# A change to a kernel

A Trainium2 kernel in raw Bass. Each change is traced through the code before it is run; then its result is given, and at the end why.

## The inputs

From the reference program:

~~~python
D_MODEL = 1024
BATCH = 1
SEQ = 512
DEPTH = 1
HEAD_DIM = 64
A_HEADS = 4
IDX_HEADS = 8
IDX_DIM = 32
DSA_TOPK_MAX = 256
B_HEADS = 4
B_KV_HEADS = 2
WINDOW = 128
C_HEADS = 4
MOBA_BLOCK = 256
MOBA_TOPK = 3
MOBA_Q_CHUNK = 64
D_HEADS = 4
Q_BLOCK = 128
N_BRANCH = 4
BRANCH_WIDTH = 4 * HEAD_DIM
PEER_HEADS = 8
N_KEYS = 128
N_EXPERTS = N_KEYS * N_KEYS
PEER_QDIM = 128
PEER_TOPK = 16
PEER_CHUNK = 128
LN_EPS = 1e-5
NEG_INF = -1e30
DEEPNORM_ALPHA = (2 * DEPTH) ** 0.25
DEEPNORM_BETA = (8 * DEPTH) ** -0.25
IN_WIDTHS = (
    A_HEADS * HEAD_DIM, HEAD_DIM, HEAD_DIM,
    IDX_HEADS * IDX_DIM, IDX_DIM, IDX_HEADS,
    B_HEADS * HEAD_DIM, B_KV_HEADS * HEAD_DIM, B_KV_HEADS * HEAD_DIM,
    C_HEADS * HEAD_DIM, C_HEADS * HEAD_DIM, C_HEADS * HEAD_DIM,
    D_HEADS * HEAD_DIM, D_HEADS * HEAD_DIM, D_HEADS * HEAD_DIM,
    N_BRANCH * D_MODEL,
)
IN_COLS = sum(IN_WIDTHS)
V_COLUMN_GROUPS = (2, 8, 11, 14)
kernel_name = 'hybrid_dsa_swa_moba_stickbreak_peer'
def setup_inputs(seed: int = 0) -> dict:
    key = jax.random.key(seed)
    ks = jax.random.split(key, 13)
    nrm = lambda k, shape: jax.random.normal(k, shape, jnp.float32)
    x = nrm(ks[0], (BATCH, SEQ, D_MODEL))
    bounds = np.concatenate([[0], np.cumsum(IN_WIDTHS)])
    col_scale = np.ones((IN_COLS,), np.float32)
    for gi in V_COLUMN_GROUPS:
        col_scale[bounds[gi]:bounds[gi + 1]] = DEEPNORM_BETA
    w_in = nrm(ks[1], (DEPTH, D_MODEL, IN_COLS)) * (D_MODEL ** -0.5) * jnp.asarray(col_scale)
    w_branch = nrm(ks[2], (DEPTH, N_BRANCH, BRANCH_WIDTH, D_MODEL)) * (BRANCH_WIDTH ** -0.5 * DEEPNORM_BETA)
    w_out = nrm(ks[3], (DEPTH, D_MODEL, D_MODEL)) * (D_MODEL ** -0.5 * DEEPNORM_BETA)
    attn_sinks = 0.5 * nrm(ks[4], (DEPTH, B_HEADS))
    ln1_g = 1.0 + 0.02 * nrm(ks[5], (DEPTH, D_MODEL))
    ln1_b = 0.02 * nrm(ks[6], (DEPTH, D_MODEL))
    peer_wq = nrm(ks[7], (DEPTH, D_MODEL, PEER_HEADS * PEER_QDIM)) * (D_MODEL ** -0.5)
    peer_subkeys = nrm(ks[8], (DEPTH, PEER_HEADS, 2, N_KEYS, PEER_QDIM // 2)) * ((PEER_QDIM // 2) ** -0.5)
    peer_u = nrm(ks[9], (DEPTH, N_EXPERTS, D_MODEL)) * (D_MODEL ** -0.5 * DEEPNORM_BETA)
    peer_v = nrm(ks[10], (DEPTH, N_EXPERTS, D_MODEL)) * ((PEER_HEADS * PEER_TOPK) ** -0.5 * DEEPNORM_BETA)
    ln2_g = 1.0 + 0.02 * nrm(ks[11], (DEPTH, D_MODEL))
    ln2_b = 0.02 * nrm(ks[12], (DEPTH, D_MODEL))
    return {'x': x, 'w_in': w_in, 'w_branch': w_branch, 'w_out': w_out, 'attn_sinks': attn_sinks,
            'ln1_g': ln1_g, 'ln1_b': ln1_b, 'peer_wq': peer_wq, 'peer_subkeys': peer_subkeys,
            'peer_u': peer_u, 'peer_v': peer_v, 'ln2_g': ln2_g, 'ln2_b': ln2_b}
def setup_inputs(seed=0):
    import zlib
    import numpy as np
    out = dict(_drawn_inputs(seed))
    spreads = {}
    factors = {'attn_sinks': 8.0,
     'ln1_g': 2.697,
     'ln1_b': 2.731,
     'peer_wq': 4.89,
     'peer_subkeys': 4.872,
     'peer_u': 5.183,
     'peer_v': 4.875,
     'ln2_g': 2.827,
     'ln2_b': 2.887}
    for name, (base, spread) in spreads.items():
        noise = np.random.default_rng([zlib.crc32(name.encode()), seed]).standard_normal(out[name].shape)
        drawn = base * np.exp(spread * noise) if base else spread * noise
        out[name] = jnp.asarray(drawn.astype(out[name].dtype))
    for name, factor in factors.items():
        out[name] = (out[name] * factor).astype(out[name].dtype)
    return out
~~~

## The kernel

This version passes the check below. Parts that the changes do not touch are left out, as marked.

~~~python
import concourse.bass as bass
from concourse import mybir
F32 = mybir.dt.float32
F32R = mybir.dt.float32r
U32 = mybir.dt.uint32
BF16 = mybir.dt.bfloat16
ALU = mybir.AluOpType
ACT = mybir.ActivationFunctionType
P = 128
S = 512
NT = S // P
DM = 1024
KC = DM // P
HD = 64
SCALE = HD ** -0.5
NH = 4
IH, ID = 8, 32
IDX_SCALE = (IH * ID) ** -0.5
TOPK = 128
EH, EK = 8, 16
NK = 128
ALPHA = 2.0 ** 0.25
EPS = 1e-5
BIG = 1.0e30
UNSEEN = -2.0e38
TAKEN = -3.0e38
SLOPES = [2.0 ** (-8.0 * i / 12) for i in range(1, 13)]
N_IDX = 3
N_FIRST = N_IDX + 6
N_FILL = 29
N_ATT = N_FIRST + N_FILL
N_MERGE = 24
U_OUT = N_ATT + N_MERGE
U_WQ = U_OUT + KC
U_EXP = U_WQ + KC
U_VAL = U_EXP + P
U_END = U_VAL + P
RAW = 4
HI_AHEAD = 3
WARM = 16
LO_AHEAD = 2
TOK = 32
BANK_EXP = N_ATT + 16
DT = S - P
NB = DT // TOK
N_QUAD = DT // 4
MARKED = 8
N_MARK = DT // MARKED
PIECES = 3
FIRST_UNITS, ROUTE_UNITS, MARK_UNITS = 16, 14, 16
TAIL = FIRST_UNITS + 3 * (ROUTE_UNITS + MARK_UNITS)
ROUTE_DOTS, MARK_DOTS = (3, 6, 6), 30
U_SLOTS, V_SLOTS = 5, 6
FMA_START, FMA_END = 2, P - 12
KEPT = 8
GATE_GROUP, GELU_GROUP = 16, 4
def routed_at(j):
    return FIRST_UNITS + (j - 1) * (ROUTE_UNITS + MARK_UNITS)
def dots_before(b):
    return sum(ROUTE_DOTS[:b]) + MARK_DOTS * b
def dots_by(k):
    if k < FIRST_UNITS:
        return 0
    b, at = divmod(k - FIRST_UNITS, ROUTE_UNITS + MARK_UNITS)
    if k >= TAIL:
        return min(P, dots_before(3) + (P - dots_before(3)) * (k - TAIL + 1) // (P - TAIL - 4))
    if at < ROUTE_UNITS:
        return dots_before(b) + ROUTE_DOTS[b] * max(0, at - 6) // (ROUTE_UNITS - 7)
    return dots_before(b) + ROUTE_DOTS[b] + MARK_DOTS * (at - ROUTE_UNITS + 1) // MARK_UNITS
HEADS = [("C", h) for h in range(NH)] + [("D", h) for h in range(NH)] + \
        [("B", h) for h in (0, 2, 1, 3)] + [("A", h) for h in range(NH)]
Y_SLOT = {"A": 0, "B": 2, "C": 4, "D": 6}
SET = {"C": 0, "B": 0, "D": 6, "A": 6}
SLOPE = {"A": SLOPES[0::3], "B": SLOPES[1::3], "C": SLOPES[2::3]}
V_CHUNK = {"A": 0, "C": 1, "D": 3, "B": 5}
UNITS = [("proj", s) for s in (6, 7, 9)] + [("proj", s) for s in range(6)] + \
        [("proj", 6 + s) for s in range(6)] + [("gate", g) for g in (0, 1)] + \
        [("proj", s) for s in (0, 1, 2, 4)] + [("gate", g) for g in (2, 3, 4)] + \
        [("proj", s) for s in (6, 7, 8)] + [("gate", g) for g in range(5, 16)]
assert len(UNITS) == N_ATT
V_UNITS = {2: (9, 0), 7: (4, 1), 8: (5, 2), 13: (10, 3), 14: (11, 4), 20: (4, 5)}
QK_DONE = {"C": 7, "D": 13, "B": 20, "A": 27}
MERGE = []
for _c in range(KC):
    if _c >= NH:
        MERGE += [("gate", 4 * _c + _n) for _n in range(4)]
    MERGE.append(("branch", _c))
assert len(MERGE) == N_MERGE
Y_SPLIT = {25: (0, 1), 26: (2,), 27: (3,), 28: (4,), 29: (5,), 30: (6,)}
N_ITEM = 32
CHOICES = [3] * 8 + [1] * 8 + [2] * 8
assert sum(CHOICES) == 3 * TOPK // 8
V_ORDER = sorted(V_UNITS)
def filled_by(s):
    return 4 if s < -1 else KC + (KC * N_FILL - KC) * (s + 1) // N_ITEM
def units_in(s):
    return range(N_FIRST + (filled_by(s - 1) if s >= 0 else 0) // KC, N_FIRST + filled_by(s) // KC)
def kind_of(s):
    return HEADS[2 * (s // 4)][0]
def soft_item(s):
    return s if s < 8 else s - 8
def keys_of(kind, t):
    return (max(t - 1, 0) * P, (1 if t == 0 else 2) * P) if kind == "B" else (0, (t + 1) * P)
def row_at(kind, t):
    return 2 * P * t if kind == "B" else P * t * (t + 1) // 2
def col_at(kt):
    return S * kt - P * kt * (kt - 1) // 2
def peer_block(nc, xT, x_rows, w_units, u_units, v_rows, u_rows, sinks, ln1_g, ln1_b, subk, ln2_g, ln2_b,
               gelu_d, gate_d, out):
    base = 16512
    def at(name, kb, shape, dt=F32):
        return nc.alloc_sbuf_tensor_at(name, shape, dt, offset=base + int(kb * 1024))
    raw = at("raw", 0, [P, RAW, DM])
    w_hi = at("w_hi", 16, [P, RAW, DM], F32R)
# ... lines 115 to 117 left out
    R = 80
    projT = at("projT", R + 0, [P, 12, S])
    v_tok = at("v_tok", R + 24, [P, 6, NT, P])
    gates = at("gates", R + 36, [P, 16, S])
    y = at("y", R + 68, [P, 8, S])
    x_raw = at("x_raw", R + 68, [P, KC, S])
    row = [at(f"row{i}", R + 84 + 4 * i, [P, 2, S]) for i in range(2)]
    ls = [at(f"ls{i}", R + 92 + 4 * i, [P, 2, S]) for i in range(2)]
    bias = ls[0]
    colw = [at(f"colw{i}", R + 100 + 4 * i, [P, 2, S]) for i in range(2)]
    tmp = at("tmp", R + 108, [P, 2, S])
    dist = at("dist", R + 113, [P, S])
    dist_w = at("dist_w", R + 115, [P, 2 * P])
    dist_a = at("dist_a", R + 116, [P, 1280])
    ident = at("ident", R + 121, [P, P])
    neg_after = at("neg_after", R + 121.5, [P, P])
    neg_ones = at("neg_ones", R + 122, [P, P])
    hide = at("hide", R + 123, [P, P])
    unseen = at("unseen", R + 123.5, [P, P])
    iota = at("iota", R + 124, [P, P])
    small = at("small", R + 124.5, [P, 160])
    numbers = at("numbers", R + 125.25, [P, P, MARKED], BF16)
    mx, nbias, rsum, esink, rinv = (small[:, 8 * i:8 * i + 8].rearrange("p (a t) -> p a t", a=2) for i in range(5))
    top8 = small[:, 40:48]
    sink_t = small[:, 48:52]
    sink8 = small[:, 52:56]
    stats = small[:, 56:104].rearrange("p (t a s) -> p t a s", t=4, a=2)
    mean_var = small[:, 104:112].rearrange("p (t s) -> p t s", t=4)
    var_eps = small[:, 112:116]
    stdev = small[:, 116:120]
    rstd = small[:, 120:124]
    newton = small[:, 124:128]
    keep_hi = [at(f"keep_hi{i}", R + 52 + 4 * i, [P, 2, S], F32R) for i in range(2)]
    keep_lo = [at(f"keep_lo{i}", R + 60 + 4 * i, [P, 2, S], F32R) for i in range(2)]
    after_r = at("after_r", R + 112, [P, P], F32R)
    ones_r = at("ones_r", R + 112.5, [P, P], F32R)
    y_hi = [at(f"y_hi{g}", R + kb, [P, S], F32R) for g, kb in enumerate((32, 34, 0, 2, 4, 6, 8, 10))]
    y_lo = [at(f"y_lo{g}", R + kb, [P, S], F32R) for g, kb in enumerate((12, 14, 18, 20, 22, 26, 28, 30))]
    x_tok = at("x_tok", R + 68, [P, NT, DM])
    m_hi = at("m_hi", R + 84, [P, KC, S], F32R)
    m_lo = at("m_lo", R + 100, [P, KC, S], F32R)
    prod = [at("prod0", R + 24, [P, S]), at("prod1", R + 16, [P, S]),
            at("prod2", R + 116, [P, S]), at("prod3", R + 118, [P, S])]
    wq_hi = at("wq_hi", R + 36, [P, RAW, DM], F32R)
    wq_lo = at("wq_lo", R + 52, [P, RAW, DM], F32R)
    ln_g = at("ln_g", R + 0, [P, DM])
    ln_b = at("ln_b", R + 4, [P, DM])
    sk_raw = at("sk_raw", R + 8, [P, EH, 2 * NK])
    sk_hi = at("sk_hi", R + 16, [P, EH, 2 * NK], F32R)
    sk_lo = at("sk_lo", R + 24, [P, EH, 2 * NK], F32R)
    q_hi = at("q_hi", R + 84, [P, EH, S], F32R)
    q_lo = at("q_lo", R + 100, [P, EH, S], F32R)
    sub = at("sub", R + 36, [P, NT, 2 * EH * NK])
    cand = at("cand", R + 0, [P, EH, 10, 8])
    s_top = at("s_top", R + 8, [P, EH, 2, EK])
    i_top = at("i_top", R + 9, [P, EH, 2, EK], U32)
    c_top = at("c_top", R + 10, [P, EH, EK])
    c_pos = at("c_pos", R + 10.5, [P, EH, EK], U32)
    c_row = at("c_row", R + 11, [P, EH * EK])
    c_col = at("c_col", R + 11.5, [P, EH * EK])
    c_line, c_low, c_eight = (at(f"c_part{i}", R + 4 + 0.5 * i, [P, EH * EK], U32) for i in range(3))
    c_last, c_second, c_other = (at(f"c_part{i}", R + 4 + 0.5 * i, [P, EH * EK]) for i in range(3, 6))
    pick = at("pick", R + 12, [P, 3, P])
    marks = at("marks", R + 14.5, [P, 5, P], BF16)
    g_sum = at("g_sum", R + 15.75, [P, 2, EH])
    g_rest = at("g_rest", R + 120, [P, P])
    match = at("match", R + 28, [P, 2, P, MARKED], BF16)
    left = at("left", R + 16, [P, 2, P, MARKED], BF16)
    right = [at(f"right{i}", R + kb, [P, 2, P, MARKED], BF16) for i, kb in enumerate((20, 24, 2))]
    gelu_t = at("gelu_t", R + 32, [P, 2, DT])
    stage = [at(f"stage{i}", R + 84 + 16 * i, [P, P, TOK]) for i in range(2)]
    eid = at("eid", R + 121.5, [P, P], U32)
    g_own = at("g_own", R + 122, [P, P])
    h_own = at("h_own", R + 122.5, [P, P])
    w_own = at("w_own", R + 123, [P, P])
    u_got = [at(f"u_got{i}", R + kb, [P, DM]) for i, kb in enumerate((36, 40, 116, 44, 48))]
    v_got = [at(f"v_got{i}", R + 84 + 4 * i, [P, DM]) for i in range(V_SLOTS)]
    own = [at(f"own{i}", R + 108 + 4 * i, [P, DM]) for i in range(2)]
    gate_in = [at("gate_in0", R + 0, [P, NB, GATE_GROUP, TOK]), at("gate_in1", 48, [P, NB, GATE_GROUP, TOK])]
    gelu_in = [at(f"gelu_in{i}", R + 56 + 6 * i, [P, GELU_GROUP, DT]) for i in range(2)]
    gh_hi = at("gh_hi", R + 24, [P, 4, DT], F32R)
    gh_lo = at("gh_lo", R + 30, [P, 4, DT], F32R)
    gh = at("gh", R + 52, [P, 2, DT])
    ln2_gt = at("ln2_gt", 72, [P, DM])
    ln2_bt = at("ln2_bt", 76, [P, DM])
    ps = nc.alloc_psum_tensor("ps", [P, 8, S], F32)
    def sem(name):
        return nc.alloc_semaphore(name)
    const_in, kidx_in, xtok_in, ln_in, sk_in, ln2_in, out_done = (sem(n) for n in (
        "const_in", "kidx_in", "xtok_in", "ln_in", "sk_in", "ln2_in", "out_done"))
# ... lines 208 to 229 left out
    route_step, gexp_in, gexp_done, pick_set, pickT_full, pickT_set = (sem(n) for n in (
        "route_step", "gexp_in", "gexp_done", "pick_set", "pickT_full", "pickT_set"))
    match_set, right_set, gate_full, gate_read, marks_step, numbers_set = (sem(n) for n in (
        "match_set", "right_set", "gate_full", "gate_read", "marks_step", "numbers_set"))
    stage_out = [sem(f"stage_out{i}") for i in range(2)]
    eid_set, dot_done, own_gelu, fma_done, own_x = (sem(n) for n in (
# ... lines 236 to 242 left out
    def wait_lo(engine, n):
        if n < U_EXP + LO_AHEAD:
            engine.wait_ge(lo_done, n + 1)
        else:
            first = U_EXP + LO_AHEAD
            if n < first + P:
                engine.wait_ge(lo_pool, n - first + 1)
            else:
                engine.wait_ge(lo_dve, n - first - P + 1)
    def hi_of(n):
        return (wq_hi if U_WQ <= n < U_WQ + RAW else w_hi)[:, n % RAW, :]
    def lo_of(n):
        return (wq_lo if U_WQ <= n < U_WQ + RAW else w_lo)[:, n % RAW, :]
    def pair_slot(p):
        return Y_SLOT[HEADS[2 * p][0]] + p % 2
    def branch_bank(c, n):
        return ps[:, (2 + n if c >= NH else (7, 6, 4, 5)[n] if c % 2 else (2, 3, 0, 1)[n]), :]
    def merged(c):
        return prod[1][:] if c == KC - 1 else branch_bank(c, 3)
    def index_bank(s):
        return ps[:, 2 + s % 4, :]
    with nc.Block() as block:
        @block.sync
        def _(sp):
            def load_unit(n, src):
                if n >= RAW:
                    wait_lo(sp, n - RAW)
                sp.dma_start(raw[:, n % RAW, :], src).then_inc(raw_in[n % RAW], 16)
# ... lines 271 to 273 left out
            for n in range(1, RAW):
                load_unit(n, w_units[n])
            sp.dma_start(sink_t, sinks.to_broadcast([P, NH])).then_inc(const_in, 16)
            for n in range(RAW, U_OUT):
                load_unit(n, w_units[n])
# ... lines 279 to 283 left out
            sp.wait_ge(unit_done, U_OUT)
            sp.dma_start(ln_g[:], ln1_g.to_broadcast([P, DM])).then_inc(ln_in, 16)
            sp.dma_start(ln_b[:], ln1_b.to_broadcast([P, DM])).then_inc(ln_in, 16)
            sp.wait_ge(sk_zero, 1)
            for half in range(2):
# ... lines 289 to 292 left out
            def load_gates(g, part):
# ... lines 294 to 296 left out
                if g == 0:
                    half = GATE_GROUP // 2
                    first = (P - KEPT, 0)[part]
                    sp.dma_start(gate_in[slot][:, :, half * part:half * part + half, :],
                                 gate_d[:, :, first:first + half, :].rearrange("b p j t -> p b j t"))\
                        .then_inc(gate_back[slot], 16)
                else:
                    first = GATE_GROUP * g - KEPT
                    sp.dma_start(gate_in[slot][:, 3 * part:3 * part + 3, :, :],
                                 gate_d[3 * part:3 * part + 3, :, first:first + GATE_GROUP, :]
                                 .rearrange("b p j t -> p b j t")).then_inc(gate_back[slot], 16)
            def load_gelu(m):
                sp.wait_ge(gh_set, GELU_GROUP * (m - 1))
                for s in range(2):
                    sp.wait_ge(gelu_out[s], 16 * (2 * m - 2))
                first = GELU_GROUP * m - KEPT
                sp.dma_start(gelu_in[m % 2][:], gelu_d[:, first:first + GELU_GROUP, :])\
                    .then_inc(gelu_back[m % 2], 16)
            for j in range(P):
# ... lines 316 to 323 left out
            for j in range(P):
                load_unit(U_VAL + j, v_rows[:, (j - KEPT) % P, :])
                if j == 5:
                    sp.wait_ge(unit_done, U_VAL)
                    sp.dma_start(ln2_gt[:], ln2_g.to_broadcast([P, DM])).then_inc(ln2_in, 16)
                    sp.dma_start(ln2_bt[:], ln2_b.to_broadcast([P, DM])).then_inc(ln2_in, 16)
                if j % GELU_GROUP == 0 and j >= 8 and j // GELU_GROUP < P // GELU_GROUP:
                    load_gelu(j // GELU_GROUP)
# ... lines 332 to 344 left out
        def _(pool):
            step = [0]
            def link(ins):
                step[0] += 1
                ins.then_inc(const_step, 1)
                pool.wait_ge(const_step, step[0])
            def select(t, op, fill, base, pattern, mult):
                link(pool.affine_select(out=t, in_=t, compare_op=op, fill=fill, base=base, pattern=pattern,
                                        channel_multiplier=mult))
            def split_lo(n, in_loop=0):
                pool.wait_ge(hi_done, in_loop + n + 1)
                pool.tensor_tensor(lo_of(n), raw[:, n % RAW, :], hi_of(n).bitcast(F32),
                                   ALU.subtract).then_inc(lo_done, 1)
            def times_g(t, g_tile, norm_sem, done):
                pool.wait_ge(norm_sem, t + 1)
                pool.tensor_tensor(x_tok[:, t, :], x_tok[:, t, :], g_tile[:], ALU.mult).then_inc(done, 1)
            exact = dict(allow_small_or_imprecise_dtypes=True)
            link(pool.memset(ident[:], 0.0))
            select(ident[:], ALU.not_equal, 1.0, 0, [[-1, P]], 1)
            split_lo(0)
            link(pool.iota(dist[:], pattern=[[-1, S]], base=S - P, channel_multiplier=1, **exact))
            select(dist[:], ALU.is_ge, BIG, S - P, [[-1, S]], 1)
            link(pool.memset(unseen[:], 0.0))
            select(unseen[:], ALU.is_ge, UNSEEN, 0, [[-1, P]], 1)
            split_lo(1)
            link(pool.iota(dist_w[:], pattern=[[-1, 2 * P]], base=P, channel_multiplier=1, **exact))
            select(dist_w[:], ALU.is_ge, BIG, P, [[-1, 2 * P]], 1)
            select(dist_w[:], ALU.is_gt, BIG, 0, [[1, 2 * P]], -1)
            split_lo(2)
            link(pool.memset(hide[:], 0.0))
            select(hide[:], ALU.is_gt, -BIG, 0, [[1, P]], -1)
            split_lo(3)
            link(pool.memset(neg_after[:], -1.0))
            select(neg_after[:], ALU.is_gt, 0.0, 0, [[-1, P]], 1)
            link(pool.memset(neg_ones[:], -1.0))
            pool.iota(iota[:], pattern=[[1, P]], base=0, channel_multiplier=0, **exact).then_inc(consts, 1)
            pool.iota(numbers[:], pattern=[[1, P], [0, MARKED]], base=0, channel_multiplier=0, **exact)\
                .then_inc(numbers_set, 1)
            for n in range(4, U_EXP + LO_AHEAD):
                if n == U_WQ + RAW:
                    pool.wait_ge(sk_hi_set, 1)
                    pool.tensor_tensor(sk_lo[:], sk_raw[:], sk_hi[:].bitcast(F32), ALU.subtract)\
                        .then_inc(sk_lo_set, 1)
                if n == U_OUT + 4:
                    pool.wait_ge(unit_done, U_OUT)
                    pool.memset(sk_raw[:], 0.0).then_inc(sk_zero, 1)
                split_lo(n)
            def expert_lo(k):
                n = U_EXP + k + LO_AHEAD
                pool.wait_ge(hi_done, n + 1)
                pool.tensor_tensor(w_lo[:, n % RAW, :], raw[:, n % RAW, :], w_hi[:, n % RAW, :].bitcast(F32),
                                   ALU.subtract).then_inc(lo_pool, 1)
            def get_u(e):
                if e >= U_SLOTS:
                    pool.wait_ge(dot_done, e - U_SLOTS + 1)
                elif e == 3:
                    pool.wait_ge(pick_set, 2)
                pool.indirect_dma_start(
                    out=u_got[e % U_SLOTS][:], out_offset=None, in_=u_rows,
                    in_offset=bass.IndirectOffsetOnAxis(ap=eid[:, e:e + 1], axis=0)).then_inc(u_in[e % U_SLOTS], 16)
            def get_v(e):
                if e >= V_SLOTS:
                    pool.wait_ge(fma_done, e - V_SLOTS + 1)
                pool.indirect_dma_start(
                    out=v_got[e % V_SLOTS][:], out_offset=None, in_=v_rows.rearrange("p a d -> (p a) d"),
                    in_offset=bass.IndirectOffsetOnAxis(ap=eid[:, e:e + 1], axis=0)).then_inc(v_in[e % V_SLOTS], 16)
            got = [0]
            def rows_to(n):
                while got[0] < min(n, P):
                    get_u(got[0])
                    got[0] += 1
# ... lines 416 to 433 left out
        def _(act):
            def split_hi(n):
                act.wait_ge(raw_in[n % RAW], 16 * (n // RAW + 1))
                if U_WQ <= n < U_WQ + RAW:
                    act.wait_ge(prod_set, 4 * KC)
                elif U_WQ + RAW <= n < U_EXP:
                    act.wait_ge(unit_done, n - 2 * RAW + 1)
                elif n >= RAW:
                    act.wait_ge(unit_done, n - RAW + 1)
                act.activation(hi_of(n), raw[:, n % RAW, :], ACT.Copy).then_inc(hi_done, 1)
            def projected(n):
                kind, k = UNITS[n]
                act.wait_ge(unit_done, n + 1)
                act.activation(projT[:, k, :] if kind == "proj" else gates[:, k, :], ps[:, n % 2, :], ACT.Copy)\
                    .then_inc(bank_read, 1)
            def v_to_tokens(n):
                act.wait_ge(vt_full, V_ORDER.index(n) + 1)
                act.activation(v_tok[:, V_UNITS[n][1]], ps[:, n % 2, :].rearrange("p (t c) -> p t c", t=NT),
                               ACT.Copy).then_inc(vt_read, 1)
            def relu_scores(first):
                for s in range(first, first + 4):
                    act.wait_ge(score_full, s + 1)
                    if s >= 2:
                        act.wait_ge(idx_added, s - 1)
                    n = (s // IH + 2) * P
                    act.activation(tmp[:, s % 2, :n], index_bank(s)[:, :n], ACT.Relu, scale=IDX_SCALE)\
                        .then_inc(relu_done, 1)
# ... lines 461 to 481 left out
            def keep_high(s):
                n = keys_of("D", s % 4)[1]
                act.wait_ge(softplus_set, s - 8 + 1)
                if s - 8 >= 2:
                    act.wait_ge(t_full, s - 1)
                act.activation(keep_hi[s % 2][:, :, :n], row[s % 2][:, :, :n], ACT.Copy).then_inc(keep_hi_set, 1)
            def weights(s):
                n = keys_of(kind_of(s), s % 4)[1]
                if kind_of(s) != "D":
                    act.wait_ge(t_full, s + 1)
                    if s >= 2:
                        act.wait_ge(pv_done, 2 * (s - 1))
                    act.activation(colw[s % 2][:, :, :n], ps[:, 4:6, :n], ACT.Copy).then_inc(t_read_act, 1)
                else:
                    act.wait_ge(t_read_dve, s - 8 + 1)
                    act.activation(colw[s % 2][:, :, :n], colw[s % 2][:, :, :n], ACT.Exp).then_inc(weight_exp, 1)
            def unit(n):
                if n + HI_AHEAD < U_END:
                    split_hi(n + HI_AHEAD)
                projected(n)
# ... lines 502 to 545 left out
            def merged_high(c):
                act.wait_ge(merge_step, 3 * c + 3)
                act.activation(m_hi[:, c, :], merged(c), ACT.Copy).then_inc(m_hi_set, 1)
            late = 0
            for k, (kind, c) in enumerate(MERGE):
                n = N_ATT + k
                if k > 0:
                    split_hi(n + HI_AHEAD)
                    if MERGE[k - 1][0] == "branch":
                        merged_high(MERGE[k - 1][1])
                if kind == "gate":
                    act.wait_ge(unit_done, n + 1)
                    act.wait_ge(prod_set, 4 * (c // 4 - NH) + 4)
# ... lines 559 to 569 left out
            def root(t, var_sem, std_sem):
                act.wait_ge(var_sem, t + 1)
                act.activation(stdev[:, t:t + 1], var_eps[:, t:t + 1], ACT.Sqrt).then_inc(std_sem, 1)
            def hT_high(t):
                act.wait_ge(hT_full, t + 1)
                act.activation(tok_hi[:, :, t * P:(t + 1) * P],
                               ps[:, 2 * t:2 * t + 2, :].rearrange("p a (c q) -> p (a c) q", c=4), ACT.Copy)\
                    .then_inc(hT_hi, 1)
# ... lines 578 to 601 left out
            def gelu_of(j):
                act.wait_ge(unit_done, U_EXP + j + 1)
                kept = j - (P - KEPT)
                if kept >= 0:
                    to = gelu_in[kept // GELU_GROUP][:, kept % GELU_GROUP, :]
                    act.activation(to, ps[:, j % 2, 0:DT], ACT.Gelu).then_inc(bank_read, 1)
                else:
                    if j >= 2:
                        act.wait_ge(gelu_out[j % 2], 16 * (j // 2))
                    act.activation(gelu_t[:, j % 2, :], ps[:, j % 2, 0:DT], ACT.Gelu).then_inc(bank_read, 1)
                    act.wait_ge(bank_read, BANK_EXP + j + 1)
                    act.dma_start(gelu_d[:, j, :], gelu_t[:, j % 2, :]).then_inc(gelu_out[j % 2], 16)
            def expert_unit(j):
                split_hi(U_EXP + j + HI_AHEAD)
                gelu_of(j)
            def take_gates(q):
                body, quad = q // 8, q % 8
                act.wait_ge(gate_full, q + 1)
                if quad == 0 and body >= 2:
                    act.wait_ge(stage_out[body % 2], 16 * (body // 2))
                act.activation(stage[body % 2][:, :, 4 * quad:4 * quad + 4],
                               ps[:, 2 + q % 3, :].rearrange("p (t j) -> p j t", t=4), ACT.Copy).then_inc(gate_read, 1)
                if quad == 7:
                    store_gates(body)
            def store_gates(body):
                act.wait_ge(gate_read, 8 * body + 8)
                act.dma_start(gate_d[body].rearrange("p j t -> p (j t)"),
                              stage[body % 2][:].rearrange("p j t -> p (j t)")).then_inc(stage_out[body % 2], 16)
            def gate_exp(b):
                act.wait_ge(gexp_in, b + 1)
                act.activation(pick[:, 2, :], pick[:, 2, :], ACT.Exp).then_inc(gexp_done, 1)
# ... lines 633 to 650 left out
            def finish_norm(t):
                root(t, var2_set, std2_set)
                act.wait_ge(shift_set, t + 1)
                act.activation(x_tok[:, t, :], x_tok[:, t, :], ACT.Identity, scale=rstd[:, t:t + 1],
                               bias=newton[:, t:t + 1]).then_inc(norm2_set, 1)
            def gh_high(j):
                act.wait_ge(gh_set, j + 1)
                if j >= 4:
                    act.wait_ge(unit_done, U_VAL + j - 3)
                act.activation(gh_hi[:, j % 4, :], gh[:, j % 2, :], ACT.Copy).then_inc(gh_hi_set, 1)
# ... lines 661 to 680 left out
        def _(dve):
            step = [0]
            def link(ins):
                step[0] += 1
                ins.then_inc(dve_step, 1)
                dve.wait_ge(dve_step, step[0])
# ... lines 687 to 709 left out
            def choose_keys(r):
                t = r // (TOPK // 8) + 1
                n, o = (t + 1) * P, row_at("A", t)
                left_over = dist_a[:, o:o + n]
                link(dve.max(top8, left_over))
                link(dve.match_replace(left_over, top8, left_over, TAKEN))
                if r % (TOPK // 8) == TOPK // 8 - 1:
                    link(dve.tensor_scalar(left_over, left_over, 0.5 * (TAKEN + UNSEEN), BIG, ALU.is_gt, ALU.mult))
                    link(dve.tensor_tensor(left_over, left_over, dist[:, S - n:S], ALU.add))
# ... lines 719 to 779 left out
            def weights(s):
                if kind_of(s) != "D":
                    return
                n = keys_of("D", s % 4)[1]
                dve.wait_ge(t_full, s + 1)
                dve.wait_ge(pv_done, 2 * (s - 1))
                sums = ps[:, 4:6, :].rearrange("p a (u b q) -> p b (a u) q", u=2, b=2)
                dve.tensor_tensor(colw[s % 2][:, :, :n].rearrange("p b (k q) -> p b k q", q=P), sums[:, :, :n // P, :],
                                  ls[s % 2][:, :, :n].rearrange("p b (k q) -> p b k q", q=P), ALU.add)\
                    .then_inc(t_read_dve, 1)
            def keep_low(s):
                n = keys_of("D", s % 4)[1]
                dve.wait_ge(keep_hi_set, s - 8 + 1)
                dve.tensor_tensor(keep_lo[s % 2][:, :, :n], row[s % 2][:, :, :n], keep_hi[s % 2][:, :, :n].bitcast(F32),
                                  ALU.subtract).then_inc(keep_lo_set, 1)
            def store_y(p):
                dve.wait_ge(pv_done, 2 * (4 * p + 4))
                dve.tensor_copy(y[:, pair_slot(p), :], ps[:, 6 + p % 2, :]).then_inc(y_set, 1)
            def y_low(p, y_):
                dve.wait_ge(y_hi_set, p + 1)
                dve.tensor_tensor(y_lo[pair_slot(p)][:], y_, y_hi[pair_slot(p)][:].bitcast(F32), ALU.subtract)\
                    .then_inc(y_lo_set, 1)
# ... lines 802 to 832 left out
            def merged_low(c):
                dve.wait_ge(m_hi_set, c + 1)
                dve.tensor_tensor(m_lo[:, c, :], merged(c), m_hi[:, c, :].bitcast(F32), ALU.subtract).then_inc(m_set, 1)
# ... lines 836 to 851 left out
            def newton_root(t):
                one = slice(t, t + 1)
                link(dve.reciprocal(rstd[:, one], stdev[:, one]))
                link(dve.tensor_scalar(newton[:, one], var_eps[:, one], rstd[:, one], rstd[:, one], ALU.mult, ALU.mult))
                link(dve.tensor_scalar(newton[:, one], newton[:, one], -0.5, 1.5, ALU.mult, ALU.add))
                link(dve.tensor_scalar(rstd[:, one], rstd[:, one], newton[:, one], None, ALU.mult))
# ... lines 858 to 893 left out
            def hT_low(t):
                dve.wait_ge(hT_hi, t + 1)
                dve.tensor_tensor(tok_lo[:, :, t * P:(t + 1) * P],
                                  ps[:, 2 * t:2 * t + 2, :].rearrange("p a (c q) -> p (a c) q", c=4),
                                  tok_hi[:, :, t * P:(t + 1) * P].bitcast(F32), ALU.subtract).then_inc(hT_lo, 1)
            def add_sum(t):
                z = x_tok[:, t, :]
                link(dve.scalar_tensor_tensor(
                    z.rearrange("p (a n) -> p a n", a=2), z.rearrange("p (a n) -> p a n", a=2), ALPHA,
                    ps[:, 2 * t:2 * t + 2, :], ALU.mult, ALU.add))
# ... lines 904 to 916 left out
            def settled(ins):
                n_step[0] += 1
                ins.then_inc(route_step, 1)
                dve.wait_ge(route_step, n_step[0])
            def value_lo(k):
                n = U_VAL + k + LO_AHEAD
                dve.wait_ge(hi_done, n + 1)
                dve.tensor_tensor(w_lo[:, n % RAW, :], raw[:, n % RAW, :], w_hi[:, n % RAW, :].bitcast(F32),
                                  ALU.subtract).then_inc(lo_dve, 1)
            def dot(e):
                dve.wait_ge(u_in[e % U_SLOTS], 16 * (e // U_SLOTS + 1))
                dve.tensor_tensor_reduce(
                    out=u_got[e % U_SLOTS][:], in0=u_got[e % U_SLOTS][:], in1=ps[:, 6:8, :].rearrange("p a n -> p (a n)"), scale=1.0, scalar=0.0,
                    op0=ALU.mult, op1=ALU.add, accum_out=h_own[:, e:e + 1]).then_inc(dot_done, 1)
            def fma(e):
                dve.wait_ge(v_in[e % V_SLOTS], 16 * (e // V_SLOTS + 1))
                if e < 2:
                    dve.tensor_scalar(own[e][:], v_got[e % V_SLOTS][:], w_own[:, e:e + 1], None, ALU.mult)\
                        .then_inc(fma_done, 1)
                else:
                    dve.wait_ge(fma_done, e - 1)
                    dve.scalar_tensor_tensor(own[e % 2][:], v_got[e % V_SLOTS][:], w_own[:, e:e + 1], own[e % 2][:],
                                             ALU.mult, ALU.add).then_inc(fma_done, 1)
            def route(b, dots_here=lambda: None):
# ... lines 941 to 961 left out
                dve.tensor_tensor(cand[:, :, 0:2, :].rearrange("p h a c -> p h (a c)"),
                                  s1[:, :, 0:1].to_broadcast([P, EH, EK]), s2, ALU.add)
                dve.tensor_tensor(cand[:, :, 2:9, :], s1[:, :, 1:8].unsqueeze(3).to_broadcast([P, EH, 7, 8]),
                                  s2[:, :, 0:8].unsqueeze(2).to_broadcast([P, EH, 7, 8]), ALU.add)
                settled(dve.tensor_tensor(cand[:, :, 9, :], s1[:, :, 8:16], s2[:, :, 0:1].to_broadcast([P, EH, 8]),
                                          ALU.add))
                dots_here()
# ... lines 969 to 981 left out
                dve.tensor_tensor(pick[:, 2, :].rearrange("p (h k) -> p h k", h=EH), c_top[:],
                                  c_top[:, :, 0:1].to_broadcast([P, EH, EK]), ALU.subtract).then_inc(gexp_in, 1)
                for h in range(EH):
                    ins = dve.max_index(c_pos[:, h, 8:16], c_top[:, h, 8:16], rows[:, h, :])
# ... lines 986 to 989 left out
                settled(dve.tensor_scalar(c_eight[:], pos, 7, 8, ALU.bitwise_and, ALU.bitwise_or))
                dve.scalar_tensor_tensor(c_last[:], c_line[:], 9.0, c_eight[:], ALU.is_equal, ALU.mult)
                dve.scalar_tensor_tensor(c_second[:], c_line[:], 1.0, c_eight[:], ALU.is_equal, ALU.mult)
                settled(dve.scalar_tensor_tensor(c_other[:], c_line[:], 9.0, c_low[:], ALU.is_lt, ALU.mult))
                dve.scalar_tensor_tensor(c_row[:], c_line[:], -1.0, c_last[:], ALU.add, ALU.max)
# ... lines 995 to 1000 left out
                for p, rank in ((0, c_row), (1, c_col)):
                    settled(dve.tensor_tensor(hot, rank[:].unsqueeze(2).to_broadcast([P, EH * EK, EK]),
                                              iota[:, 0:EK].unsqueeze(1).to_broadcast([P, EH * EK, EK]),
                                              ALU.is_equal))
                    by_head = hot.rearrange("p (h k) c -> p h k c", h=EH)
                    settled(dve.tensor_tensor(by_head, by_head,
                                              i_top[:, :, p, :].unsqueeze(2).to_broadcast([P, EH, EK, EK]), ALU.mult))
                    settled(dve.tensor_reduce(pick[:, p, :], hot, mybir.AxisListType.X, ALU.add))
                    dots_here()
# ... lines 1010 to 1017 left out
                dve.tensor_tensor(to[:].rearrange("p (h k) -> p h k", h=EH), g,
                                  g_sum[:, 1, :].unsqueeze(2).to_broadcast([P, EH, EK]), ALU.mult)\
                    .then_inc(pick_set, 1)
            def spread_picks(b):
                dve.wait_ge(pickT_full, b)
                gate = ps[:, 5, 2 * P:3 * P]
                dve.tensor_copy(marks[:, 0:2, :].rearrange("p a t -> p (a t)"), ps[:, 5, 0:2 * P])
                dve.tensor_copy(marks[:, 2, :], gate).then_inc(marks_step, 1)
                dve.wait_ge(marks_step, 4 * b - 3)
                dve.tensor_tensor(g_rest[:], gate, marks[:, 2, :], ALU.subtract).then_inc(marks_step, 1)
                dve.wait_ge(marks_step, 4 * b - 2)
                dve.tensor_copy(marks[:, 3, :], g_rest[:]).then_inc(marks_step, 1)
                dve.wait_ge(marks_step, 4 * b - 1)
                dve.tensor_tensor(marks[:, 4, :], g_rest[:], marks[:, 3, :], ALU.subtract).then_inc(marks_step, 1)
                dve.wait_ge(marks_step, 4 * b)
            def mark(m):
                s, tok = m % 2, slice(MARKED * (m % (P // MARKED)), MARKED * (m % (P // MARKED)) + MARKED)
                if m == 0:
                    dve.wait_ge(numbers_set, 1)
                if m >= 2:
                    dve.wait_ge(gate_full, 2 * (m - 1))
                first, second, *gate = (marks[:, a, tok].unsqueeze(1).to_broadcast([P, P, MARKED]) for a in range(2 + PIECES))
                if m >= 2:
                    dve.wait_ge(right_set, m - 1)
                dve.tensor_tensor(match[:, m % 2], numbers[:], second, ALU.is_equal).then_inc(match_set, 1)
                dve.tensor_tensor(left[:, s], numbers[:], first, ALU.is_equal)
                dve.wait_ge(match_set, m + 1)
                for i in range(PIECES):
                    ins = dve.tensor_tensor(right[i][:, s], match[:, m % 2], gate[i], ALU.mult)
                ins.then_inc(right_set, 1)
            def times_gelu(j):
                g, m = j // GATE_GROUP, j // GELU_GROUP
                if j >= 2:
                    dve.wait_ge(gh_lo_set, j - 1)
                if j % GATE_GROUP == 0:
                    dve.wait_ge(gate_back[g % 2], 64 * (g // 2 + 1) - (32 if g % 2 == 0 else 0))
                if j < KEPT:
                    dve.wait_ge(bank_read, BANK_EXP + P - KEPT + j + 1)
                elif j % GELU_GROUP == 0:
                    dve.wait_ge(gelu_back[m % 2], 16 * (m // 2))
                dve.tensor_tensor(gh[:, j % 2, :].rearrange("p (b t) -> p b t", b=NB),
                                  gate_in[g % 2][:, :, j % GATE_GROUP, :],
                                  gelu_in[m % 2][:, j % GELU_GROUP, :].rearrange("p (b t) -> p b t", b=NB), ALU.mult)\
                    .then_inc(gh_set, 1)
            def gh_low(j):
                dve.wait_ge(gh_hi_set, j + 1)
                dve.tensor_tensor(gh_lo[:, j % 4, :], gh[:, j % 2, :], gh_hi[:, j % 4, :].bitcast(F32),
                                  ALU.subtract).then_inc(gh_lo_set, 1)
            def add_ffn(t):
                if t == 0:
                    z = x_tok[:, 0, :]
                    dve.wait_ge(fma_done, P)
                    link(dve.scalar_tensor_tensor(z, z, ALPHA, own[0][:], ALU.mult, ALU.add))
                    link(dve.tensor_tensor(z, z, own[1][:], ALU.add))
                else:
                    dve.wait_ge(ffn_full, t)
                    add_sum(t)
            def settle_tile(t):
                z, one = x_tok[:, t, :], slice(t, t + 1)
                add_ffn(t)
                dve.bn_stats(stats[:, t, 0], z[:, 0:S])
                link(dve.bn_stats(stats[:, t, 1], z[:, S:DM]))
                link(dve.bn_aggr(mean_var[:, t], stats[:, t]))
                dve.tensor_scalar(var_eps[:, one], mean_var[:, t, 1:2], EPS, None, ALU.add).then_inc(var2_set, 1)
                dve.wait_ge(std2_set, t + 1)
                newton_root(t)
                dve.tensor_scalar(newton[:, one], mean_var[:, t, 0:1], rstd[:, one], -1.0, ALU.mult, ALU.mult)\
                    .then_inc(shift_set, 1)
            dots, fmas = [0], [0]
            def dots_to(n):
                while dots[0] < min(n, P):
                    dot(dots[0])
                    dots[0] += 1
            def fmas_to(n):
                while fmas[0] < min(n, P):
                    if fmas[0] == 0:
                        dve.wait_ge(own_gelu, 1)
                        settled(dve.tensor_tensor(w_own[:], g_own[:], h_own[:], ALU.mult))
                    fma(fmas[0])
                    fmas[0] += 1
# ... lines 1098 to 1101 left out
            for b in range(1, NT):
# ... lines 1103 to 1105 left out
                for k in range(MARK_UNITS):
                    mark(P // MARKED * (b - 1) + k)
                    dots_to(dots_by(routed_at(b) + ROUTE_UNITS + k))
            for j in range(TAIL, P):
# ... lines 1110 to 1134 left out
        def _(pe):
            def three(out_, l_hi, l_lo, r_hi, r_lo, start, stop):
                pe.matmul(out_, l_hi, r_hi, start=start, stop=False)
                pe.matmul(out_, l_hi, r_lo, start=False, stop=False)
                return pe.matmul(out_, l_lo, r_hi, start=False, stop=stop)
            def project(n, bank):
                wait_lo(pe, n)
                s = n % RAW
                tokens = slice(P, S) if n >= U_EXP else slice(0, S)
                to = ps[:, bank, 0:DT] if n >= U_EXP else ps[:, bank, :]
                for c in range(KC):
                    cols = slice(c * P, (c + 1) * P)
                    last = three(to, w_hi[:, s, cols], w_lo[:, s, cols], tok_hi[:, c, tokens], tok_lo[:, c, tokens],
                                 c == 0, c == KC - 1)
                last.then_inc(unit_done, 1)
            def att_ready(n):
                if n >= 2:
                    pe.wait_ge(bank_read, n - 1)
                if n - 2 in V_UNITS:
                    pe.wait_ge(vt_read, V_ORDER.index(n - 2) + 1)
            def att_unit(n):
                att_ready(n)
                project(n, n % 2)
            def v_to_tokens(n):
                pe.wait_ge(bank_read, n + 1)
                for t in range(NT):
                    last = pe.transpose(ps[:, n % 2, t * P:(t + 1) * P], projT[:, V_UNITS[n][0], t * P:(t + 1) * P],
                                        ident[:])
                last.then_inc(vt_full, 1)
            def index_scores(first):
                pe.wait_ge(kidx_in, 4 * 16)
                for s in range(first, first + 4):
                    t, h = s // IH + 1, s % IH
                    rows = slice(ID * (h % 4), ID * (h % 4) + ID)
                    if s >= 4:
                        pe.wait_ge(relu_done, s - 3)
                    pe.matmul(index_bank(s)[:, :(t + 1) * P], projT[rows, 6 + h // 4, t * P:(t + 1) * P],
                              projT[rows, 8, :(t + 1) * P], start=True, stop=True).then_inc(score_full, 1)
# ... lines 1173 to 1194 left out
            def wait_t_read(s):
                if kind_of(s) == "D":
                    pe.wait_ge(t_read_dve, s - 8 + 1)
                else:
                    pe.wait_ge(t_read_act, soft_item(s) + 1)
# ... lines 1200 to 1295 left out
            def warm_up():
                pe.wait_ge(const_step, 2)
                for _ in range(WARM):
                    pe.matmul(ps[:, 7, 0:P], ident[:], ident[:], start=True, stop=True)
# ... lines 1300 to 1344 left out
            late = 0
            for k, (kind, c) in enumerate(MERGE):
                n = N_ATT + k
                if kind == "gate":
                    pe.wait_ge(bank_read, max(N_ATT + late - 1, N_ATT))
                    if late == 0:
# ... lines 1351 to 1358 left out
            def add_tile(n, t, l_hi, l_lo, start, stop, column):
                s = n % RAW
                tile_ = slice(column * P, (column + 1) * P)
                h = [(ps[:, 2 * t + a, :], w_hi[:, s, a * S:a * S + S], w_lo[:, s, a * S:a * S + S]) for a in range(2)]
                for o, wh, wl in h:
                    pe.matmul(o, l_hi[:, tile_], wh, start=start, stop=False)
                    pe.matmul(o, l_hi[:, tile_], wl, start=False, stop=False)
                for o, wh, wl in h:
                    last = pe.matmul(o, l_lo[:, tile_], wh, start=False, stop=stop)
                return last
            def last_halves(first, t, operands, column):
                tile_ = slice(column * P, (column + 1) * P)
                for a in range(2):
                    o, cols = ps[:, 2 * t + a, :], slice(a * S, a * S + S)
                    for k in range(RAW):
                        s, (l_hi, l_lo) = (first + k) % RAW, operands(k)
                        last = three(o, l_hi[:, tile_], l_lo[:, tile_], w_hi[:, s, cols], w_lo[:, s, cols],
                                     False, k == RAW - 1)
                    last.then_inc(last_full, 1)
            def last_units(first, tiles, ready, operands, full, between, before=0):
                for t in tiles:
                    for k in range(RAW):
                        n = first + k
                        if t == tiles[0]:
                            wait_lo(pe, n)
# ... lines 1384 to 1390 left out
            def transpose_h(t):
                pe.wait_ge(h_set, t + 1)
                for c in range(KC):
                    last = pe.transpose(ps[:, 2 * t + c // 4, (c % 4) * P:(c % 4 + 1) * P],
                                        x_tok[:, t, c * P:(c + 1) * P], ident[:])
                last.then_inc(hT_full, 1)
            def project_half(n, bank, half):
                if half == 0:
                    pe.wait_ge(lo_done, n + 1)
                tokens = slice(half * S // 2, (half + 1) * S // 2)
                for c in range(KC):
                    cols = slice(c * P, (c + 1) * P)
                    last = three(ps[:, bank, tokens], hi_of(n)[:, cols], lo_of(n)[:, cols],
                                 tok_hi[:, c, tokens], tok_lo[:, c, tokens], c == 0, c == KC - 1)
                if half == 1:
                    last.then_inc(unit_done, 1)
# ... lines 1407 to 1440 left out
                    tile_ = slice(t * P, (t + 1) * P)
                    last = three(ps[:, 2 + f % 4, 2 * NK * a:2 * NK * a + 2 * NK], q_hi[:, h, tile_], q_lo[:, h, tile_],
                                 sk_hi[:, h, :], sk_lo[:, h, :], True, True)
                last.then_inc(sub_full, 1)
            def expert_unit(j):
                if j >= 2:
                    pe.wait_ge(bank_read, BANK_EXP + j - 1)
                project(U_EXP + j, j % 2)
            def turn_picks(b):
                pe.wait_ge(pick_set, b + 1)
                for k in range(3):
                    last = pe.transpose(ps[:, 5, k * P:(k + 1) * P], pick[:, k, :], ident[:])
                last.then_inc(pickT_full, 1)
            def gates_of(q):
                s = q // 2 % 2
                pe.wait_ge(right_set, q // 2 + 1)
                if q >= 3:
                    pe.wait_ge(gate_read, q - 2)
                for t in range(4):
                    at_ = 4 * (q % 2) + t
                    for i in range(PIECES):
                        last = pe.matmul(ps[:, 2 + q % 3, t * P:(t + 1) * P], left[:, s, :, at_], right[i][:, s, :, at_],
                                         start=i == 0, stop=i == PIECES - 1)
                last.then_inc(gate_full, 1)
            for j in range(1, FIRST_UNITS):
                expert_unit(j)
            pe.wait_ge(sub_set, 16)
            for b in range(1, NT):
                for k in range(ROUTE_UNITS):
                    expert_unit(routed_at(b) + k)
                turn_picks(b)
                for k in range(MARK_UNITS):
                    expert_unit(routed_at(b) + ROUTE_UNITS + k)
                    for quad in (2 * k, 2 * k + 1):
                        gates_of(32 * (b - 1) + quad)
            for j in range(TAIL, P):
                expert_unit(j)
            def value_unit(j):
                n = U_VAL + j
                wait_lo(pe, n)
                pe.wait_ge(gh_lo_set, j + 1)
                for t in range(1, NT):
                    last = add_tile(n, t, gh_hi[:, j % 4, :], gh_lo[:, j % 4, :], j == 0, False, t - 1)
                last.then_inc(unit_done, 1)
# ... lines 1485 to 1490 left out
def _unit(w):
    return w.reshape(KC, P, P).transpose(1, 0, 2).reshape(P, DM)
def kernel(x, w_in, w_branch, w_out, attn_sinks, ln1_g, ln1_b, peer_wq, peer_subkeys,
# ... lines 1494 to 1497 left out
    a = {k: np.asarray(v) for k, v in dict(
        x=x, w_in=w_in, w_branch=w_branch, w_out=w_out, sinks=attn_sinks, ln1_g=ln1_g, ln1_b=ln1_b,
        wq=peer_wq, subk=peer_subkeys, u=peer_u, v=peer_v, ln2_g=ln2_g, ln2_b=ln2_b).items()}
    names = ["qa", "ka", "va", "qi", "ki", "wi", "qb", "kb", "vb", "qc", "kc", "vc", "qd", "kd", "vd", "g"]
    widths = [256, 64, 64, 256, 32, 8, 256, 128, 128, 256, 256, 256, 256, 256, 256, 4 * DM]
    ends = np.cumsum(widths)
    w = {n: a["w_in"][0][:, e - m:e] for n, m, e in zip(names, widths, ends)}
    def two(n):
        return [w[n][:, :P], w[n][:, P:]]
    cat = lambda *p: np.concatenate(p, axis=1)
    gate = [w["g"][:, (g % 4) * DM + (g // 4) * P:(g % 4) * DM + (g // 4) * P + P] for g in range(32)]
    qb = w["qb"].reshape(DM, 2, 2, HD).transpose(0, 2, 1, 3).reshape(DM, 256)
    proj = two("qi") + [cat(w["va"], w["ki"], w["wi"], w["va"][:, :24])] + \
        two("qc") + two("kc") + two("vc") + two("qd") + two("kd") + two("vd") + \
        [qb[:, :P], qb[:, P:], w["kb"], w["vb"]] + two("qa") + [cat(w["ka"], w["ka"])]
    by_pair = a["w_branch"][0].copy()
    by_pair[1] = by_pair[1].reshape(2, 2, HD, DM).transpose(1, 0, 2, 3).reshape(2 * P, DM)
    proj, units = iter(proj), []
    for kind, k in UNITS:
        units.append(_unit(next(proj) if kind == "proj" else gate[k]))
    for kind, c in MERGE:
        if kind == "gate":
            units.append(_unit(gate[c]))
        else:
            b = by_pair[:, :, c * P:(c + 1) * P].reshape(8, P, P)
# ... lines 1523 to 1540 left out
    args = [nc.dram_tensor(k, v.shape, F32, kind="ExternalInput").ap() for k, v in arrays.items()]
    args.append(nc.dram_tensor("gelu_d", (P, P, DT), F32, kind="Internal").ap())
    args.append(nc.dram_tensor("gate_d", (NB, P, P, TOK), F32, kind="Internal").ap())
    args.append(nc.dram_tensor("out", (S, DM), F32, kind="ExternalOutput").ap())
# ... lines 1545 to 1548 left out
~~~

## The check

Each version is built for the chip and then run in the instruction-level simulator with its race detector on. The run must end, and the outputs must be finite and agree with the reference within bounds. A version can fail by a data race, a semaphore race, a deadlock, NaN or inf, wrong values, a read of memory that it has not written, or a refusal by the build. The simulator fills memory that was never written with NaN and refuses most reads of bytes that still belong to an earlier tile.

## Change 1, to the kernel above

~~~diff
--- before.py
+++ after.py
@@ -136,7 +136,7 @@
     unseen = at("unseen", R + 123.5, [P, P])
     iota = at("iota", R + 124, [P, P])
     small = at("small", R + 124.5, [P, 160])
-    numbers = at("numbers", R + 125.25, [P, P, MARKED], BF16)
+    numbers = at("numbers", R + 120, [P, P, 2], BF16)
     mx, nbias, rsum, esink, rinv = (small[:, 8 * i:8 * i + 8].rearrange("p (a t) -> p a t", a=2) for i in range(5))
     top8 = small[:, 40:48]
     sink_t = small[:, 48:52]
@@ -180,10 +180,10 @@
     pick = at("pick", R + 12, [P, 3, P])
     marks = at("marks", R + 14.5, [P, 5, P], BF16)
     g_sum = at("g_sum", R + 15.75, [P, 2, EH])
-    g_rest = at("g_rest", R + 120, [P, P])
-    match = at("match", R + 28, [P, 2, P, MARKED], BF16)
-    left = at("left", R + 16, [P, 2, P, MARKED], BF16)
-    right = [at(f"right{i}", R + kb, [P, 2, P, MARKED], BF16) for i, kb in enumerate((20, 24, 2))]
+    g_rest = at("g_rest", R + 120.5, [P, P])
+    match = at("match", R + 28, [P, 2, MARKED // 2, P, 2], BF16)
+    left = at("left", R + 16, [P, 2, MARKED // 2, P, 2], BF16)
+    right = [at(f"right{i}", R + kb, [P, 2, MARKED // 2, P, 2], BF16) for i, kb in enumerate((20, 24, 2))]
     gelu_t = at("gelu_t", R + 32, [P, 2, DT])
     stage = [at(f"stage{i}", R + 84 + 16 * i, [P, P, TOK]) for i in range(2)]
     eid = at("eid", R + 121.5, [P, P], U32)
@@ -378,7 +378,7 @@
             select(neg_after[:], ALU.is_gt, 0.0, 0, [[-1, P]], 1)
             link(pool.memset(neg_ones[:], -1.0))
             pool.iota(iota[:], pattern=[[1, P]], base=0, channel_multiplier=0, **exact).then_inc(consts, 1)
-            pool.iota(numbers[:], pattern=[[1, P], [0, MARKED]], base=0, channel_multiplier=0, **exact)\
+            pool.iota(numbers[:], pattern=[[1, P], [0, 2]], base=0, channel_multiplier=0, **exact)\
                 .then_inc(numbers_set, 1)
             for n in range(4, U_EXP + LO_AHEAD):
                 if n == U_WQ + RAW:
@@ -1036,11 +1036,13 @@
                     dve.wait_ge(numbers_set, 1)
                 if m >= 2:
                     dve.wait_ge(gate_full, 2 * (m - 1))
-                first, second, *gate = (marks[:, a, tok].unsqueeze(1).to_broadcast([P, P, MARKED]) for a in range(2 + PIECES))
+                first, second, *gate = (marks[:, a, tok].rearrange("p (g t) -> p g t", t=2).unsqueeze(2)
+                                        .to_broadcast([P, MARKED // 2, P, 2]) for a in range(2 + PIECES))
+                each = numbers[:].unsqueeze(1).to_broadcast([P, MARKED // 2, P, 2])
                 if m >= 2:
                     dve.wait_ge(right_set, m - 1)
-                dve.tensor_tensor(match[:, m % 2], numbers[:], second, ALU.is_equal).then_inc(match_set, 1)
-                dve.tensor_tensor(left[:, s], numbers[:], first, ALU.is_equal)
+                dve.tensor_tensor(match[:, m % 2], each, second, ALU.is_equal).then_inc(match_set, 1)
+                dve.tensor_tensor(left[:, s], each, first, ALU.is_equal)
                 dve.wait_ge(match_set, m + 1)
                 for i in range(PIECES):
                     ins = dve.tensor_tensor(right[i][:, s], match[:, m % 2], gate[i], ALU.mult)
@@ -1459,8 +1461,8 @@
                 for t in range(4):
                     at_ = 4 * (q % 2) + t
                     for i in range(PIECES):
-                        last = pe.matmul(ps[:, 2 + q % 3, t * P:(t + 1) * P], left[:, s, :, at_], right[i][:, s, :, at_],
-                                         start=i == 0, stop=i == PIECES - 1)
+                        last = pe.matmul(ps[:, 2 + q % 3, t * P:(t + 1) * P], left[:, s, at_ // 2, :, at_ % 2],
+                                         right[i][:, s, at_ // 2, :, at_ % 2], start=i == 0, stop=i == PIECES - 1)
                 last.then_inc(gate_full, 1)
             for j in range(1, FIRST_UNITS):
                 expert_unit(j)
~~~

### Trace

1. Hunks in the diff's order.
 - `numbers` moves from `R + 125.25`, `[P, P, MARKED]` BF16 (2048 bytes a partition) to `R + 120`, `[P, P, 2]` BF16 (512 bytes).
 - `g_rest` moves from `R + 120` to `R + 120.5`, still 512 bytes. `match`, `left` and `right` get the shape `[P, 2, 4, P, 2]` at the old addresses.
 - The pool `iota` of `numbers` takes the pattern `[[1, P], [0, 2]]`. It still increments `numbers_set`.
 - `mark` builds `first`, `second` and `gate` as `[P, 4, P, 2]` broadcasts, and adds the view `each` of `numbers`.
 - `gates_of` indexes `left` and `right` with `at_ // 2` and `at_ % 2`.

2. Sizes of the marking buffers. The old `[P, 2, P, 8]` BF16 is 2·128·8·2 = 4096 bytes. The new `[P, 2, 4, P, 2]` is 2·4·128·2·2 = 4096 bytes. The addresses `R+28`, `R+16`, `R+20`, `R+24` and `R+2` are unchanged, so nothing in these three names reaches a new neighbour.

3. Is the new layout indexed consistently between DVE and PE? `marks[:, a, tok]` holds 8 tokens. `rearrange("p (g t) -> p g t", t=2)` gives token 2g+t, `unsqueeze(2)` gives `[P, 4, 1, 2]`, and the broadcast gives `[P, 4, 128, 2]`. `each` goes from `[P, 1, 128, 2]` to the same shape. `left[:, s]` is `[P, 4, P, 2]`, so entry (g, e, t) compares e with token 2g+t.
 PE reads `left[:, s, at_ // 2, :, at_ % 2]`. For q=0, t=0, `at_`=0 gives (0, 0). For q=1, t=3, `at_`=7 gives (3, 1), token 7. A middle trip, q=50 with t=1, gives `at_`=1, g=0, parity 1, s = 25 % 2 = 1. `mark(25)` wrote s=1. The indices agree.

4. Are the operands legal? Each DVE operand has a partition dimension and three free dimensions, like the `cand[:, :, 2:9, :]` addition already in `route`. The innermost run is two BF16 elements at step 1. The PE operands have 128 partitions and 128 columns at a step of 2 elements (4 bytes). That is a smaller stride than the former 8 elements, and every element is 2-byte aligned. The PSUM output and its `start`/`stop` flags are unchanged. This closes.

5. Do the waits in `mark` still hold the slots? `dve.wait_ge(gate_full, 2 * (m - 1))` and `dve.wait_ge(right_set, m - 1)` are kept, and so is `dve.wait_ge(match_set, m + 1)`. For m=2 the values are 2 and 1: PE has finished both quads of m=0. For m=47 they are 92 and 46. No increment was moved or removed, so no wait loses its producer.

6. `g_rest` at `R + 120.5` to `R + 121`: who else holds it? `ident` starts at `R + 121`, and `prod3` covers `R + 118` to `R + 120`. `g_rest` is written in `spread_picks` and read two instructions later under `marks_step` waits. Any early tenant of those bytes is finished with long before routing, so this use is write first, read next.

7. `numbers` at `R + 120` to `R + 120.5`: who else holds it? `u_got[2]` at `R + 116` is 4096 bytes and ends exactly at `R + 120`. `prod3` ends there too. The remaining candidate is `dist_a = at("dist_a", R + 116, [P, 1280])`. In F32 it is 1280·4 = 5120 bytes, so it spans `R + 116` to `R + 121`. The new `numbers` covers its bytes 4096 to 4607, elements 1024 to 1151.
 The old `g_rest` also lay inside this range, but it is written freshly each time it is used. `numbers` is different: it is written once at setup and must last. Its former place lay past `small`, which ends at `R + 125.125`, out of every other printed buffer.

8. When is each tenant written? The only printed writer of `numbers` is the pool `iota` straight after the one that increments `consts`, before `for n in range(4, U_EXP + LO_AHEAD)`. The first reader is `mark(0)`, after `dve.wait_ge(numbers_set, 1)`, in the expert phase. Between them comes the index selection of branch A.

9. Does that selection really write elements 1024 to 1151? `choose_keys(r)` takes `t = r // 16 + 1`, and `CHOICES` sums to 48, so r runs 0 to 47.
 - r=0: t=1, `row_at("A", 1)` = 128·1·2/2 = 128, n=256: elements 128 to 383.
 - r=20: t=2, offset 384, n=384: 384 to 767.
 - r=32 to 47: t=3, offset 128·3·4/2 = 768, n=512: 768 to 1279.
 Each of the last sixteen calls runs `match_replace(left_over, top8, left_over, TAKEN)` over all 512 elements. At r=47, `tensor_scalar` and then the `tensor_tensor` addition of `dist[:, S - n:S]` rewrite all of them. Elements 1024 to 1151 are keys 256 to 383 of token tile 3, so the 512 bytes of `numbers` are fully overwritten.

10. What does `mark(0)` then compare with? After r=47 a chosen key holds a distance and any other holds about 1e30 plus a distance. Read as BF16 pairs, `numbers[p, e, 0]` is the low half of an F32 word and `numbers[p, e, 1]` its high half. For a chosen key with a small integer distance the low half is 0 and the high half is that distance. For the other keys the halves are 0xF2CA and 0x7149, large finite values. Neither lane is 0, 1, ..., 127 along e. The equality with `first` and `second` therefore lights wrong positions or none, and differently on each partition.
 `gates_of` multiplies these masks, `take_gates` stores them to `gate_d`, and `times_gelu` uses them for tokens 128 to 511. The FFN contribution of three token tiles is wrong. With `peer_u` and `peer_v` scaled by about 5, that is no rounding matter.

11. Could NaN come first? The halves above are finite, `is_equal` yields 0 or 1, and the gates are finite. Nothing printed turns this into inf.

12. Could the detector report the overlap as a race first? The pool `iota` and DVE's first write of tile 3 in `dist_a` touch the same bytes. Tile 3 scores have s = 16 to 23, and the loops that place `index_scores` are left out. If PE has passed a unit n ≥ 4 by then, `wait_lo(pe, n)` demanded `lo_done` ≥ 5, from a pool instruction behind the `iota`. The chain through `score_full` and `relu_done` would then order the two writes. With 24 scores in six calls and six units 3 to 8 before the first item, that placement is likely but unseen. The later read in `mark` is on DVE, behind DVE's own linked writes, so it adds no printed race.

13. Forecast: layout, shapes, waits and PE indices close. The certain fault is that `numbers` now lives inside `dist_a` and is destroyed by `choose_keys` for tile 3 before `mark` uses it. No rewrite follows. Wrong finite outputs are expected on every schedule; a race report over the setup write is only possible.

Verdict before the run: it gives wrong values (chance of passing: 3 in 100).

### Result

The version read memory that it had not written, or went out of bounds.

~~~text
RuntimeError: Attempt to read data for sbuf tensor numbers_76 (id: 33) accessed memory that's potentially conflicting with
  - dist_a_68 (line 112, 
~~~

## Trying a fix

Steps 7 to 9 found it: `numbers_76` is `numbers` at `R + 120`, and `dist_a_68`, where the message is cut, is the tenant that overwrites it. The repair can supply 512 bytes that last from setup; the former start, `R + 125.25`, is free.

~~~diff
--- before.py
+++ after.py
@@ -137,5 +137,5 @@
     iota = at("iota", R + 124, [P, P])
     small = at("small", R + 124.5, [P, 160])
-    numbers = at("numbers", R + 120, [P, P, 2], BF16)
+    numbers = at("numbers", R + 125.25, [P, P, 2], BF16)
     mx, nbias, rsum, esink, rinv = (small[:, 8 * i:8 * i + 8].rearrange("p (a t) -> p a t", a=2) for i in range(5))
     top8 = small[:, 40:48]
~~~

`numbers` now ends at `R + 125.75`, inside the 2048 bytes it held before, past the end of `small` at `R + 125.125`, so `choose_keys` no longer reaches it. `g_rest` stays at `R + 120.5`, where each use writes before it reads. The remaining risk is what the first stop hid: the four-dimensional broadcasts and the PE step of two elements have not yet been exercised in marking. Their indices agree on both engines, so a pass is expected. Chance of passing: 94 in 100.

The patched version passed the check.

The run confirms the address as the fault and passes the new layout, though nothing was run on a chip. The patch cures it: the setup write of `numbers` now survives until marking. It gives up only the move to `R + 120`; the smaller `numbers`, the moved `g_rest`, the paired masks and the PE indices stay. No other printed place needs mending, since `g_rest`, still inside `dist_a`, is rewritten before each read.

## Why change 1 failed

The deciding rule comes from the check's text: most reads of bytes that still belong to an earlier tile are refused. Before the change, `numbers` began past `small`, clear of every printed buffer, so its one setup write lasted. `numbers_set` only says that the `iota` ran, not that its bytes survived. On a chip, by the code, `mark` would compare picks with the selection's leftovers, and the gates of tokens 128 to 511 would be wrong (not run).

The trace in hindsight. Steps 7 to 9 found the overlap and the overwrite. The wrong step is 13, with step 10 behind it: "Wrong finite outputs are expected on every schedule". It assumed that the simulator would let `mark(0)` read the overwritten bytes under the name `numbers`. The stated check refuses such a read, so the run ends there and no output exists to compare. Step 10 describes what a chip would compute, not what the check meets first. Steps 11 and 12 weighed NaN and a race but never the refused read.

In step 10 one claim is too wide: "lights wrong positions or none". The low half of a chosen key with a small distance is 0, which is the right number at e = 0, so a right position can still be lit by chance. The conclusion is unaffected. Step 12 left open whether the setup write was ordered before the selection's writes; the patched version does not have that overlap.

To carry over. When a constant written once at setup is moved to a new address, list every buffer whose byte range overlaps the constant's new range and that may be written between the constant's setup write and its last read. Under this check, most reads through the constant's name of bytes that such a write has overwritten are refused before any wrong value can reach an output.
